# A change to a kernel

A Trainium2 kernel in raw Bass. Each change is traced through the code before it is run; then its result is given, and at the end why.

## The inputs

From the reference program:

~~~python
D_MODEL = 1024
BATCH = 1
SEQ = 1024
DEPTH = 1
DEC_BATCH = 8
DEC_SEQ = 4
PAST_LEN = 8192
PAGE_SIZE = 128
D_MIX = D_MODEL
D_CONV = D_MIX // 2
D_LRU = D_MIX - D_CONV
CONV_GROUPS = 8
LRU_HEADS = 8
LRU_HEAD_DIM = D_LRU // LRU_HEADS
CONV_WIDTH = 31
LRU_CONV_WIDTH = 4
LRU_C = 8.0
D_FF = 2816
D_PLE = 256
D_IN = 2 * D_CONV + 2 * D_LRU
EPS = 1e-6
FFN_RES_WEIGHT = 0.5
kernel_name = "hymba_conformer_rglru_macaron_step"
~~~

The reference program's inputs, by name, type and shape:

~~~text
x_prompt: float32 [1, 1024, 1024]
x_sample: float32 [8, 4, 1024]
cache_conv: float32 [1, 8, 30, 512]
state_lru_conv: float32 [1, 8, 3, 512]
state_lru_h: float32 [1, 8, 512]
p_prompt: float32 [1, 1, 1024, 256]
p_sample: float32 [1, 8, 4, 256]
ffn1_pre_g: float32 [1, 1024]
ffn1_post_g: float32 [1, 1024]
ffn1_w_gu: float32 [1, 1024, 5632]
ffn1_w_down: float32 [1, 2816, 1024]
mix_pre_g: float32 [1, 1024]
mix_post_g: float32 [1, 1024]
w_in: float32 [1, 1024, 2048]
conv_w: float32 [1, 31, 512]
conv_b: float32 [1, 512]
conv_norm_g: float32 [1, 512]
lru_conv_w: float32 [1, 4, 512]
lru_conv_b: float32 [1, 512]
lru_wa: float32 [1, 8, 64, 64]
lru_ba: float32 [1, 512]
lru_wx: float32 [1, 8, 64, 64]
lru_bx: float32 [1, 512]
lru_lambda: float32 [1, 512]
w_out: float32 [1, 1024, 1024]
ffn2_pre_g: float32 [1, 1024]
ffn2_post_g: float32 [1, 1024]
ffn2_w_gu: float32 [1, 1024, 5632]
ffn2_w_down: float32 [1, 2816, 1024]
ple_norm_g: float32 [1, 1024]
ple_w_gate: float32 [1, 1024, 1024]
ple_w_proj: float32 [1, 256, 1024]
ple_post_g: float32 [1, 1024]
~~~

## The kernel

This version passes the check below. Parts that the changes do not touch are left out, as marked.

~~~python
from contextlib import ExitStack
import concourse.bass as bass
from concourse import mybir
F32 = mybir.dt.float32
F32R = mybir.dt.float32r
ALU = mybir.AluOpType
ACT = mybir.ActivationFunctionType
P = 128
D = 1024
KT = D // P
FF = 2816
NJ = 4
PLE = 256
PT = PLE // P
SEQ, NB, DEC = 1024, 8, 4
TOK = SEQ + NB * DEC
NC = 3
C = TOK // NC
LAST = SEQ - 2 * C
CW, LW = 31, 4
CH, LH = CW - 1, LW - 1
BLK = 32
NBLK = 2 * NB + 1 + SEQ // BLK
NOUT = NBLK - 1
CG = 8
CSLOT = BLK // CG
EPS = 1e-6
G = 2
# ... lines 29 to 32 left out
SQ = 3
BANKS = 6
STEP = NC * (2 * G + KT)
# ... lines 36 to 40 left out
for _name, _n in VECTORS:
    ROW[_name] = sum(n for _, n in VECTORS[:len(ROW)])
NROWS = sum(n for _, n in VECTORS)
def ring_plan():
    at, n = {}, 0
# ... lines 46 to 57 left out
    n = at["ffn", 0] + NI * STEP
    for c in range(NC):
        for t in range(4):
            put("vg", c, t)
# ... lines 62 to 76 left out
    n += NI * STEP
    for c in range(NC):
        for q in range(4):
            for t in range(4):
# ... lines 81 to 84 left out
                put("ple", c, q, t)
# ... lines 86 to 91 left out
NORMS = ([("pre1", c, KT) for c in range(NC)]
         + [(n, c, KT) for c in range(NC) for n in ("post1", "pre2")]
         + [("conv", c, NJ) for c in range(NC)]
         + [(n, c, KT) for c in range(NC) for n in ("post2", "pre3")]
         + [(n, c, KT) for c in range(NC) for n in ("post3", "pre4")]
         + [("post4", c, KT) for c in range(NC)])
NORM = {(n, c): i for i, (n, c, _) in enumerate(NORMS)}
TILES = [t for _, _, t in NORMS]
BEHIND = [i for i, (n, _, _) in enumerate(NORMS) if not n.startswith("pre")]
# ... lines 101 to 103 left out
def aux_plan():
    at, n = {}, 0
    first = NORM["conv", 0]
    def norm(i):
        nonlocal n
        at["norm", i], at["spread", i] = n, n + 1
        n += 2
    for i in range(first):
        norm(i)
    for p, slots in enumerate(PAIR_SLOTS):
        for t in slots:
            at["conv", t] = n
# ... lines 116 to 120 left out
    for i in range(first, len(NORMS)):
        norm(i)
    return at
RING, RING_N = ring_plan()
AUX = aux_plan()
WIDE0 = {"ffn1": 0, "mix": 2 * NI, "ffn2": 2 * NI + 8 + 4 * NC, "ple": 4 * NI + 8 + 4 * NC}
N_WIDE = WIDE0["ple"] + 4 * NC
def gate_at(f, i, c):
    if isinstance(i, int) and i == NI - 1:
        return RING["ffn", f] + (4 + KT) * c
    if isinstance(i, int) and i == 0 and f == 0:
        return RING["ffn", f] + 4 * c - KT * (NC - 1 - c)
    if isinstance(i, int) and i == 0 and c == NC - 1:
        return RING["ffn", f] + (4 + KT) * c
    return RING["ffn", f] + 4 * c
# ... lines 136 to 143 left out
def build(nc, a, out):
    ctx = ExitStack()
    with ctx:
        base = (nc.sbuf_base + 63) // 64 * 64
        at = [base]
        def place(name, shape, dt=F32, offset=None):
            size = 4
            for s in shape[1:]:
                size *= s
            if offset is None:
                offset = at[0]
                at[0] += (size + 31) // 32 * 32
            t = nc.alloc_sbuf_tensor_at(name, [P] + list(shape[1:]), dt, offset=offset)
            return t, offset, offset + (size + 31) // 32 * 32
        def tile(name, shape, dt=F32):
            return place(name, shape, dt)[0]
        x_hi = tile("x_hi", [P, KT, TOK], F32R)
        x_lo = tile("x_lo", [P, KT, TOK], F32R)
        w_hi = [tile(f"w_hi{s}", [P, KT * WIDE], F32R) for s in range(2)]
        w_lo = [tile(f"w_lo{s}", [P, KT * WIDE], F32R) for s in range(2)]
        raw = tile("raw", [P, KT * WIDE])
        rstd_pre = tile("rstd_pre", [P, TOK])
        rstd_post, norm_at, _ = place("rstd_post", [P, 2, C])
        ssum = tile("ssum", [P, 2, C])
# ... lines 168 to 174 stand in the diff
        sp = tile("sp", [P, 8, NJ])
        st_out = tile("st_out", [P, NJ, 36])
        pool0 = at[0]
        acc = tile("acc", [P, KT, TOK])
        a_hi = tile("a_hi", [P, G, TOK], F32R)
        a_lo = tile("a_lo", [P, G, TOK], F32R)
        wd_hi, wd_at, _ = place("wd_hi", [P, G * D], F32R)
        wd_lo = tile("wd_lo", [P, G * D], F32R)
        tmp_g, tmp_at, _ = place("tmp_g", [P, 2, C])
        tmp_u = tile("tmp_u", [P, 2, C])
        tmp_s = tile("tmp_s", [P, 2, C])
        tmp_a = tile("tmp_a", [P, 2, C])
        rawd, rawd_at, _ = place("rawd", [P, G * D])
        ffn_end = at[0]
# ... lines 189 to 194 left out
        at[0] = pool0
        y_hi, yh_at, _ = place("y_hi", [P, KT, TOK], F32R)
# ... lines 197 to 199 left out
        gt_last, _, e = place("gt_last", [P, NBLK, BLK], offset=g_at)
# ... lines 201 to 203 left out
        gt_even, _, mix_end = place("gt_even", [P, NBLK, BLK], offset=even_at)
        gt_odd, _, eo = place("gt_odd", [P, NBLK, BLK], offset=yl_at + 6 * row)
        assert eo <= g_at
        assert max(ffn_end, mix_end) <= nc.sbuf_usable_end, (ffn_end, mix_end, nc.sbuf_usable_end)
        zt, _, e = place("zt", [P, SEQ // BLK + NB, BLK], offset=norm_at)
        assert e <= sq_at
        zs = place("zs", [P, NB, BLK], offset=sq_at)[0]
        rev, _, e = place("rev", [P, NJ, 4 * BLK], offset=norm_at)
        assert e <= norm_at + 2 * 4 * C
        toep_mid = place("toep_mid", [P, CG, 2, P], offset=yl_at + 2 * row)[0]
        conv = place("conv", [P, NJ, TOK], offset=yl_at)[0]
        hs = place("hs", [P, NJ, TOK], offset=yl_at + 4 * row)[0]
        gate_raw = place("gate_raw", [P, 2, NJ, P], offset=yl_at + 2 * row)[0]
        ux_p, _, e = place("ux_p", [P, 2, LH + C], offset=yh_at)
        ux_s, _, e = place("ux_s", [P, 2, NB, LH + DEC], offset=e)
        lru_q = place("lru_q", [P, 2, C], offset=e)[0]
        xc_hi, _, e = place("xc_hi", [P, 2, C], F32R, offset=e)
        lru_a = place("lru_a", [P, 2, C], offset=e)[0]
        xc_lo, _, e = place("xc_lo", [P, 2, C], F32R, offset=e)
        gw_hi, _, e = place("gw_hi", [P, 2, NJ, P], F32R, offset=e)
        gw_lo, _, e = place("gw_lo", [P, 2, NJ, P], F32R, offset=e)
        xc, _, e = place("xc", [P, 2, C], offset=e)
        lru_r, _, e = place("lru_r", [P, 2, C], offset=e)
        lru_i, _, e = place("lru_i", [P, 2, C], offset=e)
        toep_first, _, e = place("toep_first", [P, CG, 2, P], offset=e)
        assert e <= yl_at
        glu = place("glu", [P, 2, C], offset=yl_at + 4 * row)[0]
        oc, _, e = place("oc", [P, KT, C], offset=g_at)
        st_stage, _, e = place("st_stage", [P, NJ * P], offset=e)
        ge, _, e = place("ge", [P, 2, C], offset=e)
        assert e <= mix_end
        toep_dram = nc.dram_tensor("toeplitz", (NJ * P, 2, BLK, BLK), F32, kind="Internal").ap()
        ps = ctx.enter_context(nc.psum_tensor("ps", [P, BANKS, 512], F32))
        ps_aux = ctx.enter_context(nc.psum_tensor("ps_aux", [P, 2, 512], F32))
# ... lines 238 to 245 left out
        def rstd_tile(i):
            name, c, _ = NORMS[i]
            if name.startswith("pre"):
# ... lines 249 to 256 left out
        def conv_row(j):
            return conv_mid[:, :] if j == 2 else conv[:, j, :]
        def st_in(j, r0, r1):
            return params[:, 2 * P + 32 * j + r0:2 * P + 32 * j + r1]
        def sem(name):
            return ctx.enter_context(nc.semaphore(name))
# ... lines 263 to 268 left out
        aux_free = sem("aux_free")
# ... lines 270 to 334 left out
        def wide_src(v):
# ... lines 336 to 341 left out
            if v < WIDE0["ple"]:
                v -= WIDE0["ffn2"]
                return gu_src[1][v % 2, v // 2]
            return pg_src[(v - WIDE0["ple"]) % 4]
        def wide_gain(v):
# ... lines 347 to 352 left out
            return "ffn2_pre_g" if v < WIDE0["ple"] else "ple_norm_g"
        def wide_last_use(v):
            if v < WIDE0["mix"] or WIDE0["ffn2"] <= v < WIDE0["ple"]:
# ... lines 356 to 358 left out
                return STEP * i + gate_at(f, i, 2) + 2 + 2 * (v % 2)
            if v < WIDE0["mix"] + 8:
                u = v - WIDE0["mix"]
                return RING["vg", 2, 1 + 2 * u] + 1 if u < 2 else RING["in", u, 2, 1] + 1
# ... lines 363 to 365 left out
            c, q = divmod(v - WIDE0["ple"], 4)
            return RING["ple", c, q, 3] + 1
        @block.sync
        def _(sp_eng):
# ... lines 370 to 416 left out
            def load_toep(t):
# ... lines 418 to 420 left out
                else:
                    eng.wait_ge(aux_full, AUX["conv", t - 2] + 1)
# ... lines 423 to 446 left out
            for dst, r in ((out["lconv_p"][0, 0], 0),
                           (out["lconv_s"][0].rearrange("b w n -> (b w) n"), LH),
                           (out["h_p"][0], LH + NB * LH), (out["h_s"][0], LH + NB * LH + 1)):
                eng.dma_start(dst, st_stage[r:r + dst.shape[0], :]).then_inc(states_out, 16)
# ... lines 451 to 468 left out
            for v in range(WIDE0["ple"] + 2, N_WIDE):
# ... lines 470 to 478 left out
        def _(eng):
            eng.memset(ident[:, :], 0.0).then_inc(const_ready, 1)
            eng.memset(ones[:, :], 1.0).then_inc(const_ready, 1)
# ... lines 482 to 509 left out
            eng.wait_ge(psum_full, RING["ffn", 0] + NI * STEP)
# ... lines 511 to 513 left out
            eng.wait_ge(sq_done, SQ0[NORM["pre2", 2] + 1])
# ... lines 515 to 520 left out
            eng.wait_ge(aux_full, AUX["conv", CSLOT - 1] + 1)
            load_cache(2)
            eng.wait_ge(gt_done, 6)
            zero_blocks(3, 2)
            store_states(2)
            store_states(3)
        @block.tensor
        def _(eng):
            def bank(n, ncols=C):
                if n >= BANKS:
                    eng.wait_ge(psum_free, n - BANKS + 1)
                return ps[:, n % BANKS, 0:ncols]
            def bank_at(base_n, off):
                eng.wait_ge(psum_free, base_n + (off - BANKS + 1))
            def passes(dst, wh, wl, xh, xl, first, last):
# ... lines 536 to 541 stand in the diff
            def tile_product(dst, s, t, c):
                for k in range(KT):
                    wh, wl = wide(s, k, t)
                    mm = passes(dst, wh, wl, x_hi[:, k, cols(c)], x_lo[:, k, cols(c)],
                                k == 0, k == KT - 1)
                mm.then_inc(psum_full, 1)
            def start_products(n0, specs, c):
                dsts = [bank(n0 + i) for i in range(len(specs))]
                for k in range(KT):
                    eng.wait_ge(psum_free, RING["xT", c, k] + 1)
                    for dst, (s, t) in zip(dsts, specs):
                        wh, wl = wide(s, k, t)
                        mm = passes(dst, wh, wl, x_hi[:, k, cols(c)], x_lo[:, k, cols(c)],
                                    k == 0, k == KT - 1)
                        if k == KT - 1:
                            mm.then_inc(psum_full, 1)
            def norm_sum(name, c):
                i = NORM[name, c]
                n = AUX["norm", i]
                eng.wait_ge(add_done, ADD0[i + 1])
                if n >= 2:
                    eng.wait_ge(aux_free, n - 1)
                for q in range(3):
                    t0 = min(P * q, C - P)
                    mm = eng.matmul(ps_aux[:, n % 2, q:q + 1], ssum[:, i % 2, t0:t0 + P],
                                    ones[:, 0:1], start=True, stop=True)
                mm.then_inc(aux_full, 1)
            def norm_spread(name, c):
                i = NORM[name, c]
                n = AUX["spread", i]
                eng.wait_ge(inv_done, i + 1)
                eng.wait_ge(aux_free, n - 1)
                for q in range(3):
                    w = min(P, C - P * q)
                    mm = eng.matmul(ps_aux[:, n % 2, P * q:P * q + w],
                                    std[:, 4 + q:5 + q].broadcast_to([P, P]), ident[:, P - w:P],
                                    start=True, stop=True)
                mm.then_inc(aux_full, 1)
            def down_products(f, i, c):
                Q, off = NI * NC * G * f, down_at(f, i, c)
                eng.wait_ge(a_lo_done, i * (NC * G) + (Q + 2 * c + 2))
                for m in range(KT):
                    bank_at(i * STEP, off + m)
                    dst = ps[:, (off + m) % BANKS, 0:C]
                    for t in range(G):
                        sl = slice(t * D + m * P, t * D + m * P + P)
                        mm = passes(dst, wd_hi[:, sl], wd_lo[:, sl], a_hi[:, t, cols(c)],
                                    a_lo[:, t, cols(c)], t == 0, t == G - 1)
                    mm.then_inc(psum_full, 1)
            SPECS = [(0, 0), (0, 1), (1, 0), (1, 1)]
            def gate_products(f, i, c, hook=None):
                for t, (s, h) in enumerate(SPECS):
                    if c == 0 and h == 0:
                        wide_ready(f, i, s)
                    off = gate_at(f, i, c) + t
                    bank_at(i * STEP, off)
                    tile_product(ps[:, off % BANKS, 0:C], s, h, c)
                    if hook:
                        hook(c, t)
            def wide_ready(f, i, s):
                eng.wait_ge(wide_lo, i * 4 + (2 * WIDE0[f"ffn{f + 1}"] + 2 * (s + 1)))
            def down_ready(f, i):
                eng.wait_ge(down_lo, i + (NI * f + 1))
            def ffn_step(f, i):
                for c in range(NC):
                    gate_products(f, i, c)
                down_ready(f, i)
                for c in range(NC):
                    down_products(f, i, c)
            def ffn_first(f, x0, hook):
                for c in range(NC):
                    eng.wait_ge(x_lo_done, x0 + PAIRS * (c + 1))
                    gate_products(f, 0, c, hook)
# ... lines 615 to 623 stand in the diff
                for c in range(NC):
                    def hook(c, t):
                        if c == 1:
                            if t == 1:
                                norm_sum(post, 0)
                            if t == 2:
# ... lines 630 to 635 stand in the diff
                                norm_sum(post, 1)
                            if t == 3:
                                norm_spread(post, 1)
# ... lines 639 to 648 stand in the diff
                        norm_sum(post, 2)
                    if n == 3:
                        norm_spread(post, 2)
                return hook
            def to_features(src, n, c, k):
                dst = bank(n)
                for q in range(3):
                    w = min(P, C - P * q)
                    mm = eng.transpose(dst[:, P * q:P * q + w],
                                       src(3 * c + q)[0:w, k * P:k * P + P], ident[0:w, 0:w])
                mm.then_inc(psum_full, 1)
            eng.wait_ge(const_ready, 4)
            for c in range(NC):
                eng.wait_ge(x_read[c], 48 + 16 * (c == 2))
                for k in range(KT):
                    to_features(piece, RING["xT", c, k], c, k)
                if c == 0:
                    eng.wait_ge(rows_in, 16 * (len(VECTORS) + 3))
                    dst = bank(RING["params"], 512)
                    eng.transpose(dst[:, 0:NROWS], rows[0:NROWS, 0:P], ident[0:NROWS, 0:NROWS])
                    eng.transpose(dst[:, P:P + CW * NJ], rows[0:CW * NJ, P:2 * P],
                                  ident[0:CW * NJ, 0:CW * NJ])
                    for j in range(NJ):
# ... lines 672 to 677 stand in the diff
                if c == 0:
                    eng.wait_ge(wide_lo, 4)
                start_products(gate_at(0, 0, c) + 2, SPECS[2:3], c)
                norm_spread("pre1", c)
                start_products(gate_at(0, 0, c) + 3, SPECS[3:], c)
            down_ready(0, 0)
            for c in range(NC):
                down_products(0, 0, c)
            with eng.Fori(1, NI - 1) as i:
# ... lines 687 to 694 stand in the diff
                        eng.wait_ge(wide_lo, 2 * (WIDE0["mix"] + 2))
                    tile_product(bank(RING["vg", c, n]), n // 2, n % 2, c)
                    behind(4 * c + n)
                    if (c, n) == (2, 1):
                        norm_sum("pre2", 2)
                    if (c, n) == (2, 2):
                        norm_spread("pre2", 2)
            def lru_gates(x):
                j, c, t = lru_tile(x)
                for g, which in enumerate("ri"):
                    n = AUX[which, x]
                    eng.wait_ge(aux_free, n - 1)
                    passes(ps_aux[:, n % 2, 0:C], gw_hi[:, g, j, :], gw_lo[:, g, j, :],
                           xc_hi[:, x % 2, :], xc_lo[:, x % 2, :], True, True
                           ).then_inc(aux_full, 1)
            def in_unit(u, behind=None):
                eng.wait_ge(wide_lo, 2 * (WIDE0["mix"] + u + 1))
                for c in range(NC):
                    for t in range(2):
                        tile_product(bank(RING["in", u, c, t]), u % 2, t, c)
                        if behind:
                            behind(2 * c + t)
            def conv_slot(t):
                j, s = divmod(t, CSLOT)
                n = AUX["conv", t]
                eng.wait_ge(aux_free, n - 1)
# ... lines 721 to 724 left out
                for cc in range(CG):
                    dst = ps_aux[:, n % 2, cc * NOUT:cc * NOUT + NOUT]
                    for back in range(2):
                        mm = eng.matmul(dst, toep(t)[:, cc, back, :],
# ... lines 729 to 731 left out
            in_unit(2)
            in_unit(3)
            for p, slots in enumerate(PAIR_SLOTS):
                u, c = 4 + p // NC, p % NC
                if c == 0:
                    eng.wait_ge(wide_lo, 2 * (WIDE0["mix"] + u + 1))
                for t in range(2):
                    tile_product(bank(RING["in", u, c, t]), u % 2, t, c)
                for slot in slots:
                    conv_slot(slot)
                if p == 0:
                    eng.wait_ge(gw_lo_done, 1)
                eng.wait_ge(xc_lo_done, p + 1)
                for x in (2 * p, 2 * p + 1):
# ... lines 746 to 753 stand in the diff
            n = RING["state"]
            eng.wait_ge(psum_free, n - BANKS + 1)
            for j in range(NJ):
                mm = eng.transpose(ps[0:36, n % BANKS, j * P:j * P + P], st_out[:, j, :], ident[:, :])
            mm.then_inc(psum_full, 1)
            in_unit(7, lambda n: gelu_hook(n + 6))
            def out_unit(c, q):
                v = WIDE0["mix"] + 8 + 4 * c + q
                eng.wait_ge(wide_lo, 2 * (v + 1))
                if q == 0:
                    eng.wait_ge(yc_lo_done, NJ * (c + 1))
                    eng.wait_ge(yb_lo_done, 8 + 2 * c)
                for t in range(2):
                    dst = bank(RING["wout", c, 2 * q + t])
                    for k in range(KT):
                        wh, wl = wide(v % 2, k, t)
                        mm = passes(dst, wh, wl, y_hi[:, k, cols(c)], y_lo[:, k, cols(c)],
                                    k == 0, k == KT - 1)
                    mm.then_inc(psum_full, 1)
                    out_norms(c, 2 * q + t)
            def out_norms(c, n):
                if c == 0:
                    if n == 0:
# ... lines 777 to 782 stand in the diff
                        norm_spread("pre3", c - 2)
                    norm_sum("post2", c - 1)
                if n == 3:
                    norm_spread("post2", c - 1)
            for c in range(NC):
                for q in range(4):
                    out_unit(c, q)
            def hook(c, n):
                if c == 0:
                    out_norms(3, n)
            ffn_first(1, 3 * PAIRS, hook)
            with eng.Fori(1, NI - 1) as i:
                ffn_step(1, i)
            ffn_last(1, "post3", "pre4")
# ... lines 797 to 805 stand in the diff
                if q == 0:
                    eng.wait_ge(x_lo_done, 6 * PAIRS + PAIRS * (c + 1))
# ... lines 808 to 813 stand in the diff
                    behind(1)
                if (c, q) == (0, 0):
                    eng.wait_ge(down_lo, 2 * NI + 1)
                    eng.wait_ge(psum_free, RING["pT", 2, 1] + 1)
                for t in range(2):
                    dst = bank(RING["ple", c, q, 2 + t])
                    for k in range(PT):
                        sl = slice(k * D + (2 * q + t) * P, k * D + (2 * q + t) * P + P)
                        mm = passes(dst, wd_hi[:, sl], wd_lo[:, sl], a_hi[:, k, cols(c)],
                                    a_lo[:, k, cols(c)], k == 0, k == PT - 1)
                    mm.then_inc(psum_full, 1)
            def to_tokens(c):
                for q in range(3):
                    w = min(P, C - P * q)
                    for half in range(2):
                        n = RING["yT", c, 2 * q + half]
                        eng.wait_ge(psum_free, n - BANKS + 1)
                        for k in range(4):
                            kk = 4 * half + k
                            eng.wait_ge(y_fin, PAIRS * c + kk // 2 + 1)
                            mm = eng.transpose(ps[0:w, n % BANKS, k * P:k * P + P],
                                               acc[:, kk, C * c + P * q:C * c + P * q + w],
                                               ident[:, :])
                        mm.then_inc(psum_full, 1)
            for q in range(4):
                ple_unit(0, q)
            ple_unit(1, 0)
            ple_unit(1, 1)
            ple_unit(1, 2)
            norm_sum("pre4", 2)
            ple_unit(1, 3)
            norm_spread("pre4", 2)
            norm_sum("post4", 0)
# ... lines 847 to 857 stand in the diff
            to_tokens(2)
        @block.scalar
        def _(eng):
            own = [0]
            def done(ins):
                own[0] += 1
                ins.then_inc(act_own, 1)
                eng.wait_ge(act_own, own[0])
            def split_half(v, h, s=None, gain=None, last_use=None):
                if s is None:
                    s, gain = v % 2, wide_gain(v)
                if last_use is None and v >= 2:
                    last_use = wide_last_use(v - 2)
                if last_use is not None and h == 0:
                    eng.wait_ge(psum_full, last_use)
# ... lines 873 to 889 left out
            def square(i, m, src, src_sem=None, count=None, offset=0.0):
                if src_sem is not None:
                    eng.wait_ge(src_sem, count)
                if m == 0:
                    if i > 1:
                        eng.wait_ge(aux_full, AUX["norm", i - 2] + 1)
                    dst = ssum[:, i % 2, :]
                else:
# ... lines 898 to 900 left out
                    dst = sq[:, n % SQ, :]
                eng.activation(dst, src, ACT.Square, bias=offset).then_inc(sq_done, 1)
            def root(name, c):
                i = NORM[name, c]
                n = AUX["norm", i]
# ... lines 906 to 908 left out
                eng.activation(std[:, 0:3], ps_aux[:, n % 2, 0:3], ACT.Sqrt,
                               scale=1.0 / (P * TILES[i]), bias=eps_t[:, :]).then_inc(aux_free, 1)
            def spread(name, c):
                i = NORM[name, c]
                n = AUX["spread", i]
                eng.wait_ge(aux_full, n + 1)
                eng.activation(rstd_tile(i), ps_aux[:, n % 2, 0:C], ACT.Copy).then_inc(aux_free, 1)
            def squares(name, c, src, sem_, count0):
                i = NORM[name, c]
                for m in range(TILES[i]):
                    square(i, m, src(m), sem_, count0 + m + 1)
            def apply_pair(name, c, x0, src, q):
                i = NORM[name, c]
# ... lines 922 to 926 left out
            def silu(f, i, c, h):
                R, Q = RING["ffn", f], NI * NC * G * f
                q, n = NC * G * i + (Q + 2 * c + h), STEP * i + (gate_at(f, i, c) + h)
# ... lines 930 to 933 left out
            def hidden_hi(f, i, c, h):
                R, Q = RING["ffn", f], NI * NC * G * f
                eng.wait_ge(prod_done, NC * G * i + (Q + 2 * c + h + 1))
                if not isinstance(i, int) or i:
                    eng.wait_ge(psum_full, STEP * i + (R - STEP + 4 * NC + KT * (c + 1)))
# ... lines 939 to 957 left out
            def halves(f, i):
                def next_half(s, h):
# ... lines 960 to 962 left out
                    else:
                        split_half(i * 2 + (V + 2 + s), h, s, f"ffn{f + 1}_pre_g",
                                   i * STEP + (gate_at(f, i, 2) + 2 + 2 * s))
                return next_half
            def down_hi_part(f, i):
                split_down(i + NI * f, None if isinstance(i, int) and i == 0
                           else i * STEP + RING["ffn", f])
# ... lines 970 to 976 left out
            def down_squares(f, post, c):
                for m in range(KT):
                    square(NORM[post, c], m, acc_tile(c, m)[:, 0, :], psum_free,
                           (NI - 1) * STEP + down_at(f, NI - 1, c) + m + 1)
            def ffn_last(f, post, pre, x0):
                i = NI - 1
                for c in range(NC):
                    def hook(at):
                        if c == 0 and at == "g0":
                            down_hi_part(f, i)
                        if c == 1 and at == "g1":
                            root(post, 0)
                            if f == 0:
                                eng.wait_ge(taps_out, 16 * 2 * NJ)
                            spread(post, 0)
                        if c == 2 and at == "u0":
                            root(pre, 0)
                            spread(pre, 0)
                            root(post, 1)
                            spread(post, 1)
                    hidden_chunk(f, i, c, halves(f, i), hook)
                    for q in range(4 if c else 0):
                        apply_pair(pre, c - 1, x0, acc_tile, q)
                        if c == 2 and q > 1:
                            halves(f, i)(1, q - 2)
                    if (f, c) != (1, 2):
                        down_squares(f, post, c)
# ... lines 1004 to 1014 left out
            for c in range(NC):
                for k in range(KT):
                    n = RING["xT", c, k]
                    eng.wait_ge(psum_full, n + 1)
                    eng.activation(x_hi[:, k, cols(c)], ps[:, n % BANKS, 0:C], ACT.Copy)
                    square(NORM["pre1", c], k, ps[:, n % BANKS, 0:C])
# ... lines 1021 to 1042 left out
            ffn_last(0, "post1", "pre2", 0)
            def p_to_features():
                for c in range(NC):
                    for k in range(PT):
                        n = RING["pT", c, k]
                        eng.wait_ge(psum_full, n + 1)
                        eng.activation(a_hi[:, k, cols(c)], ps[:, n % BANKS, 0:C], ACT.Copy
# ... lines 1050 to 1054 left out
            def glu_batch(c):
                for t in range(2):
                    sigmoid_glu(2 * c + t, RING["vg", c, 2 + t])
            root("pre2", 1)
            spread("pre2", 1)
            root("post1", 2)
            spread("post1", 2)
            glu_batch(0)
            for q in range(4):
                apply_pair("pre2", 2, 0, acc_tile, q)
            glu_batch(1)
            root("pre2", 2)
            spread("pre2", 2)
# ... lines 1068 to 1072 left out
            def conv_evict(t):
                j, s = divmod(t, CSLOT)
                n = AUX["conv", t]
# ... lines 1076 to 1078 left out
                src = ps_aux[:, n % 2, 0:CG * NOUT].rearrange("p (cc m) -> p m cc", cc=CG)
                eng.activation(zt[:, 0:SEQ // BLK, CG * s:CG * s + CG], src[:, 2 * NB:NOUT, :],
                               ACT.Copy)
                eng.activation(zt[:, SEQ // BLK:, CG * s:CG * s + CG], src[:, 0:2 * NB:2, :],
                               ACT.Copy).then_inc(aux_free, 1)
# ... lines 1084 to 1093 left out
            def lru_gates(p):
                if p:
                    eng.wait_ge(scan_done, 2 * p)
                for x in (2 * p, 2 * p + 1):
                    j, t = lru_tile(x)[0], x % 2
                    for which, dst, bias in (("r", lru_r, "lru_ba"), ("i", lru_i, "lru_bx")):
                        n = AUX[which, x]
                        eng.wait_ge(aux_full, n + 1)
                        eng.activation(dst[:, t, :], ps_aux[:, n % 2, 0:C], ACT.Sigmoid,
                                       bias=vec(bias, j)).then_inc(aux_free, 1)
            def lru_decay(p):
                for x in (2 * p, 2 * p + 1):
                    j, t = lru_tile(x)[0], x % 2
                    eng.wait_ge(aux_free, AUX["r", x] + 1)
# ... lines 1108 to 1134 left out
            def yb_hi(n):
                j, c, t = lru_tile(n)
                eng.wait_ge(yb_done, n + 1)
                if n == 0:
                    eng.wait_ge(aux_full, AUX["i", 11] + 1)
                eng.activation(y_hi[:, NJ + j, cols(c)], ge[:, n % 2, :], ACT.Copy
                               ).then_inc(yb_hi_done, 1)
            def conv_squares(c):
                for j in range(NJ):
                    square(NORM["conv", c], j, conv_row(j)[:, cols(c)], conv_back, 2 * NJ,
# ... lines 1145 to 1153 left out
            for n in range(12):
# ... lines 1155 to 1164 left out
                if part == 3:
                    root("conv", c)
                if part == 0 and c:
                    spread("conv", c - 1)
# ... lines 1169 to 1171 left out
            spread("conv", 2)
            conv_silu(2)
            def oc_copy(c, m):
# ... lines 1175 to 1180 left out
                eng.activation(oc_tile(c, m)[:, 0, :], ps[:, n % BANKS, 0:C], ACT.Copy
                               ).then_inc(psum_free, 1)
            def behind_out(c, m):
                if m == 1 and c > 1:
                    root("pre3", c - 2)
                if m == 2:
                    if c > 1:
                        spread("pre3", c - 2)
# ... lines 1189 to 1191 left out
                for q in {4: (0,), 5: (1,), 7: (2, 3)}.get(m, ()):
                    apply_pair("pre3", c - 1, 3 * PAIRS, oc_tile, q)
            for c in range(NC):
# ... lines 1195 to 1200 left out
                for m in range(KT):
                    square(NORM["post2", c], m, oc_tile(c, m)[:, 0, :], psum_free,
                           RING["wout", c, m] + 1)
            def hook(c, at):
# ... lines 1205 to 1207 left out
                if c < 2 and at == "lo":
                    for q in (2 * c, 2 * c + 1):
                        apply_pair("pre3", 2, 3 * PAIRS, oc_tile, q)
                if (c, at) == (1, "lo"):
                    root("pre3", 2)
                    spread("pre3", 2)
# ... lines 1214 to 1216 left out
            ffn_last(1, "post3", "pre4", 6 * PAIRS)
            def gate_unit(c, q, hook=None):
                for t in range(2):
                    eng.wait_ge(psum_free, RING["ple", c, q, t] + 1)
# ... lines 1221 to 1224 left out
                v = WIDE0["ple"] + 4 * c + q + 2
                if v < N_WIDE:
                    split_wide(v)
            def z_squares(c):
                i = NORM["post4", c]
                for m in range(KT):
                    square(i, m, acc[:, m, cols(c)], psum_free,
                           RING["ple", c, m // 2, 2 + m % 2] + 1)
            def stage_out(c):
                for q in range(3):
# ... lines 1235 to 1237 left out
                    for half in range(2):
# ... lines 1239 to 1242 left out
                        eng.activation(y_stage[0:w, n % 2, 512 * half:512 * half + 512],
                                       ps[0:w, k % BANKS, :], ACT.Copy).then_inc(psum_free, 1)
            split_down(2 * NI, RING["ffn", 1] + NI * STEP)
            gate_unit(0, 0, p_to_features)
            root("pre4", 1)
            down_squares(1, "post3", 2)
            gate_unit(0, 1, lambda: spread("pre4", 1))
            root("post3", 2)
            spread("post3", 2)
            for q in range(4):
                apply_pair("pre4", 2, 6 * PAIRS, acc_tile, q)
# ... lines 1254 to 1256 left out
            root("pre4", 2)
            gate_unit(1, 3)
            spread("pre4", 2)
            root("post4", 0)
            gate_unit(2, 0)
            spread("post4", 0)
            z_squares(1)
            gate_unit(2, 1)
            root("post4", 1)
            gate_unit(2, 2)
            stage_out(0)
            spread("post4", 1)
            gate_unit(2, 3)
            z_squares(2)
            root("post4", 2)
            spread("post4", 2)
# ... lines 1273 to 1275 left out
        def _(eng):
# ... lines 1277 to 1284 left out
            def bank(n):
                eng.wait_ge(psum_full, n + 1)
                return ps[:, n % BANKS, 0:C]
            def bank_at(reg, n):
                eng.wait_ge(psum_full, reg + (n + 1))
                return ps[:, n % BANKS, 0:C]
# ... lines 1291 to 1324 left out
            def add_squares(name, c):
                i = NORM[name, c]
                for m in range(1, TILES[i]):
                    add_square(i, m)
            def invert(name, c):
                i = NORM[name, c]
                eng.wait_ge(aux_free, AUX["norm", i] + 1)
                if i:
                    eng.wait_ge(aux_full, AUX["spread", i - 1] + 1)
                eng.reciprocal(std[:, 4:7], std[:, 0:3]).then_inc(inv_done, 1)
            def rstd(name, c):
                i = NORM[name, c]
                eng.wait_ge(aux_free, AUX["spread", i] + 1)
                return rstd_tile(i)
            def apply_pair(post, c, x0, src, gain, pre, q):
                r, m, two = rstd(post, c), 2 * q, src(c, 2 * q, 2)
# ... lines 1341 to 1349 left out
                eng.tensor_tensor(two, two, f32(x_lo[:, m:m + 2, cols(c)]), ALU.add
                                  ).then_inc(x_new if pre else y_fin, 1)
                for p in ((q - 1, q) if q == 3 else (q - 1,)):
                    if pre and p >= 0:
# ... lines 1354 to 1357 left out
                        for k in (2 * p, 2 * p + 1):
                            if k:
                                add_square(NORM[pre, c], k)
            def scaled(f, i, c, h, up):
                R, Q = RING["ffn", f], NI * NC * G * f
                q, off = NC * G * i + (Q + 2 * c + h), gate_at(f, i, c) + 2 * up + h
                src = bank_at(i * STEP, off)
# ... lines 1365 to 1368 left out
            def hidden(f, i, c, h):
                R, Q = RING["ffn", f], NI * NC * G * f
                q, n = NC * G * i + (Q + 2 * c + h), STEP * i + (gate_at(f, i, c) + 2 + h)
# ... lines 1372 to 1382 left out
            def hidden_chunk(f, i, c, next_tile, hook=None):
                hook = hook or (lambda at: None)
                if isinstance(i, int) and i == 0:
                    rstd(f"pre{1 + 2 * f}", c)
# ... lines 1387 to 1415 left out
            def down(f, i, c, m):
                off = down_at(f, i, c) + m
                src = bank_at(i * STEP, off)
# ... lines 1419 to 1421 left out
                before = down_at(f, None, c) + m - STEP
                eng.wait_ge(psum_free, STEP * i + (before + 1))
# ... lines 1424 to 1444 left out
            def ffn_last(f, post, pre, x0):
                i = NI - 1
                for c in range(NC):
                    def pair(q):
                        if c:
                            apply_pair(post, c - 1, x0, acc_tile, half_gain(f), pre, q)
                    def hook(at):
                        if c == 0 and at == "g0":
                            split_down(i + NI * f)
                        if c and at == "g1":
                            invert(*((post, 0) if c == 1 else (pre, 0)))
                        if c == 2 and at == "u0":
                            invert(post, 1)
# ... lines 1458 to 1467 left out
                    if (f, c) != (1, 2):
                        add_squares(post, c)
            def p_to_features():
                for c in range(NC):
                    for k in range(PT):
                        n = RING["pT", c, k]
                        eng.wait_ge(pt_hi, PT * c + k + 1)
                        eng.tensor_tensor(a_lo[:, k, cols(c)], ps[:, n % BANKS, 0:C],
                                          f32(a_hi[:, k, cols(c)]), ALU.subtract
                                          ).then_inc(psum_free, 1)
            def vectors():
                eng.wait_ge(psum_full, RING["params"] + 1)
                src = ps[:, RING["params"] % BANKS, :]
# ... lines 1481 to 1515 left out
            for c in range(NC):
                i = NORM["pre1", c]
                for k in range(KT):
                    n = RING["xT", c, k]
                    eng.wait_ge(sq_done, SQ0[i] + k + 1)
                    eng.tensor_tensor(x_lo[:, k, cols(c)], ps[:, n % BANKS, 0:C],
# ... lines 1522 to 1538 left out
            ffn_last(0, "post1", "pre2", 0)
# ... lines 1540 to 1554 left out
            def value(n, c, j):
                put_g(c, j, bank(n), rstd("pre2", c))
            def glu_gate(n, c, j):
                b = glu_n[0] % 2
                src = bank(n)
                if glu_n[0] >= 2:
                    eng.wait_ge(glu_done, glu_n[0] - 1)
                eng.tensor_tensor(glu[:, b, :], src, rstd("pre2", c), ALU.mult
                                  ).then_inc(psum_free, 1)
                glu_n[0] += 1
            def glu_mult(k, c, j):
                eng.wait_ge(sig_done, k + 1)
                w = parts(c)
                dst = gsrc[j % 2][:, C * c:C * c + w]
                ins = eng.tensor_tensor(dst, dst, glu[:, k % 2, 0:w], ALU.mult)
                if c == 2:
                    dst = new_tokens(j)
                    ins = eng.tensor_tensor(
                        dst, dst, glu[:, k % 2, w:C].rearrange("p (b t) -> p b t", b=NB), ALU.mult)
                ins.then_inc(glu_done, 1)
            def vg_chunk(c, hook=None):
                for t in range(4):
                    if t < 2:
                        value(RING["vg", c, t], c, t)
                    else:
                        glu_gate(RING["vg", c, t], c, t - 2)
                    if hook:
                        hook(t)
                for j in range(2):
                    eng.wait_ge(psum_free, RING["vg", c, j] + 1)
                    glu_mult(2 * c + j, c, j)
            def last_pair(q):
                apply_pair("post1", 2, 0, acc_tile, half_gain(0), "pre2", q)
            def hook(t):
                if t == 1:
                    invert("pre2", 1)
                if t == 2:
                    invert("post1", 2)
            eng.wait_ge(psum_full, RING["vg", 0, 0] + 1)
# ... lines 1594 to 1599 left out
            invert("pre2", 2)
            vg_chunk(2, lambda t: t == 1 and split_wide(WIDE0["mix"] + 2))
            eng.wait_ge(psum_full, RING["ffn", 0] + NI * STEP)
            eng.memset(gate_raw[:, :, :, :], 0.0).then_inc(gate_zero, 1)
            def to_blocks(j):
                eng.wait_ge(glu_done, 6 * (j // 2 + 1))
                if j == 2:
                    eng.wait_ge(aux_full, AUX["conv", CSLOT - 1] + 1)
# ... lines 1608 to 1616 left out
            def to_channels(j):
                eng.wait_ge(aux_free, AUX["conv", CSLOT * j + CSLOT - 1] + 1)
# ... lines 1619 to 1641 left out
            def lru_front(x):
# ... lines 1643 to 1653 left out
                src = bank(RING["in", 4 + x // 6, c, t])
                r = rstd("pre2", c)
# ... lines 1656 to 1665 left out
                for tap in range(LW):
# ... lines 1667 to 1673 left out
                    for dst, s_ in pieces:
                        if tap == 0:
                            ins = eng.tensor_scalar(dst, s_, wt, vec("lru_conv_b", j), ALU.mult,
                                                    ALU.add)
                        else:
                            ins = eng.scalar_tensor_tensor(dst, s_, wt, dst, ALU.mult, ALU.add)
# ... lines 1680 to 1693 left out
            def lru_input(p):
                eng.wait_ge(aux_free, AUX["i", 2 * p + 1] + 1)
# ... lines 1696 to 1751 left out
            def gelu_in(n):
                j, c, t = lru_tile(n)
                src = bank(RING["in", 6 + n // 6, c, t])
                if n >= 2:
                    eng.wait_ge(yb_lo_done, n - 1)
                eng.tensor_tensor(ge[:, n % 2, :], src, rstd("pre2", c), ALU.mult
# ... lines 1758 to 1770 left out
            def conv_scale(c):
                r = rstd("conv", c)
# ... lines 1773 to 1783 left out
            for n in range(12):
# ... lines 1785 to 1787 left out
                if n == 6:
# ... lines 1789 to 1791 left out
                    eng.tensor_copy(st_stage[0:36, :], ps[0:36, k % BANKS, :]).then_inc(psum_free, 1)
# ... lines 1793 to 1797 left out
                if part == 1:
                    for j in range(1, NJ):
                        add_square(NORM["conv", c], j)
                if part == 3:
                    invert("conv", c)
# ... lines 1803 to 1813 left out
            def out_pair(c, q):
                apply_pair("post2", c, 3 * PAIRS, oc_tile, mix_gain, "pre3", q)
            for c in range(NC):
                for q in range(4):
                    split_wide(WIDE0["mix"] + 8 + 4 * c + q + 2)
                    if c > 1 and q == 0:
                        invert("pre3", c - 2)
# ... lines 1821 to 1827 left out
            def hook(c, at):
                if (c, at) == (0, "g1"):
                    invert("pre3", 1)
# ... lines 1831 to 1836 left out
            for c in range(NC):
# ... lines 1838 to 1840 left out
                if c == 1:
                    for d in range(2):
# ... lines 1843 to 1846 left out
                        if d == 0:
                            invert("pre3", 2)
# ... lines 1849 to 1853 left out
            ffn_last(1, "post3", "pre4", 6 * PAIRS)
            split_down(2 * NI)
            def ple_unit(c, q):
                for t in range(2):
                    src = bank(RING["ple", c, q, t])
                    eng.tensor_tensor(acc[:, 2 * q + t, cols(c)], src, rstd("pre4", c), ALU.mult
# ... lines 1860 to 1862 left out
                for t in range(2):
                    n = 8 * c + 2 * q + t
                    src = bank(RING["ple", c, q, 2 + t])
# ... lines 1866 to 1868 left out
                v = WIDE0["ple"] + 4 * c + q + 2
                if v < N_WIDE:
                    split_wide(v)
            def finish(c, q):
                apply_pair("post4", c, None, acc_tile, lambda m: vec("ple_post_g", m), None, q)
            ple_unit(0, 0)
            invert("pre4", 1)
            add_squares("post3", 2)
            ple_unit(0, 1)
            invert("post3", 2)
            for q in range(4):
                apply_pair("post3", 2, 6 * PAIRS, acc_tile, half_gain(1), "pre4", q)
                ple_unit(*divmod(q + 2, 4))
            add_squares("post4", 0)
            ple_unit(1, 2)
            invert("pre4", 2)
            ple_unit(1, 3)
            invert("post4", 0)
# ... lines 1887 to 1889 left out
            add_squares("post4", 1)
            ple_unit(2, 1)
            invert("post4", 1)
# ... lines 1893 to 1895 left out
            eng.wait_ge(psum_free, RING["ple", 2, 3, 0])
# ... lines 1897 to 1899 left out
            add_squares("post4", 2)
            invert("post4", 2)
# ... lines 1902 to 1935 left out
~~~

## The check

Each version is built for the chip and then run in the instruction-level simulator with its race detector on. The run must end, and the outputs must be finite and agree with the reference within bounds. A version can fail by a data race, a semaphore race, a deadlock, NaN or inf, wrong values, a read of memory that it has not written, or a refusal by the build. The simulator fills memory that was never written with NaN and refuses most reads of bytes that still belong to an earlier tile.

## Change 1, to the kernel above

~~~diff
--- before.py
+++ after.py
@@ -168,7 +168,8 @@
         std = tile("std", [P, 8])
         sq, sq_at, _ = place("sq", [P, SQ, C])
         ident = tile("ident", [P, P])
-        ones = tile("ones", [P, P])
+        ones, ones_at, _ = place("ones", [P, P])
+        ones_r = place("ones_r", [P, P], F32R, offset=ones_at)[0]
         params = tile("params", [P, 3 * P])
         half_g = tile("half_g", [P, 2 * KT])
         eps_t = tile("eps_t", [P, 1])
@@ -536,6 +537,10 @@
                 eng.matmul(dst, wl, xh, start=first, stop=False)
                 eng.matmul(dst, wh, xl, start=False, stop=False)
                 return eng.matmul(dst, wh, xh, start=False, stop=last)
+            def keep_busy(n):
+                for _ in range(n):
+                    eng.matmul(ps_aux[:, 0, 3 * P:4 * P], ones_r[:, :], ones_r[:, :],
+                               start=True, stop=True)
             def wide(s, k, t):
                 sl = slice(k * WIDE + t * P, k * WIDE + t * P + P)
                 return w_hi[s][:, sl], w_lo[s][:, sl]
@@ -615,9 +620,11 @@
                     if c == 1:
                         down_ready(f, 0)
                         down_products(f, 0, 0)
+                        keep_busy(110)
                         norm_sum("pre3", 2)
                         down_products(f, 0, 1)
                         norm_spread("pre3", 2)
+                keep_busy(18)
                 down_products(f, 0, 2)
             def ffn_last(f, post, pre):
                 i = NI - 1
@@ -630,6 +637,7 @@
                                 norm_spread(post, 0)
                         if c == 2:
                             if t == 1:
+                                keep_busy(60)
                                 norm_sum(pre, 0)
                             if t == 2:
                                 norm_spread(pre, 0)
@@ -639,10 +647,13 @@
                     gate_products(f, i, c, hook)
                     if c == 0:
                         down_ready(f, i)
+                    if c < 2:
+                        keep_busy(18)
                     down_products(f, i, c)
-            def norms_behind(post, pre):
+            def norms_behind(post, pre, busy):
                 def hook(n):
                     if n == 1:
+                        keep_busy(busy)
                         norm_sum(pre, 1)
                     if n == 2:
                         norm_spread(pre, 1)
@@ -672,6 +683,7 @@
                         mm = eng.transpose(dst[:, 2 * P + 32 * j:2 * P + 32 * j + 32],
                                            st_rows[0:32, j * P:j * P + P], ident[0:32, 0:32])
                     mm.then_inc(psum_full, 1)
+                    keep_busy(40)
                     eng.wait_ge(wide_lo, 2)
                 start_products(gate_at(0, 0, c), SPECS[:2], c)
                 norm_sum("pre1", c)
@@ -687,8 +699,10 @@
                 ffn_step(0, i)
             ffn_last(0, "post1", "pre2")
             eng.wait_ge(wide_lo, 2 * (WIDE0["mix"] + 1))
-            behind = norms_behind("post1", "pre2")
+            behind = norms_behind("post1", "pre2", 150)
             for c in range(NC):
+                if c == 2:
+                    keep_busy(60)
                 eng.wait_ge(x_lo_done, PAIRS * (c + 1))
                 for n in range(4):
                     if (c, n) == (0, 2):
@@ -746,8 +760,12 @@
                     lru_gates(x)
             def gelu_hook(n):
                 if n % 4 == 3:
+                    if n == 3:
+                        keep_busy(50)
                     norm_sum("conv", n // 4)
                 if n % 4 == 0 and n:
+                    if n == 8:
+                        keep_busy(60)
                     norm_spread("conv", n // 4 - 1)
             in_unit(6, gelu_hook)
             eng.wait_ge(scan_done, 12)
@@ -777,6 +795,7 @@
                         norm_spread("conv", 2)
                     return
                 if c > 1 and n == 1:
+                    keep_busy((100, 150)[c - 2])
                     norm_sum("pre3", c - 2)
                 if n == 2:
                     if c > 1:
@@ -797,9 +816,11 @@
             def p_to_features():
                 eng.wait_ge(p_read, 16 * 10)
                 for c in range(NC):
+                    if c == 2:
+                        keep_busy(90)
                     for k in range(PT):
                         to_features(lambda i: p_in[:, i, :], RING["pT", c, k], c, k)
-            behind = norms_behind("post3", "pre4")
+            behind = norms_behind("post3", "pre4", 0)
             def ple_unit(c, q):
                 v = WIDE0["ple"] + 4 * c + q
                 eng.wait_ge(wide_lo, 2 * (v + 1))
@@ -808,6 +829,8 @@
                 for t in range(2):
                     tile_product(bank(RING["ple", c, q, t]), v % 2, t, c)
                     if (c, t) == (0, 0) and q in (1, 2):
+                        if q == 1:
+                            keep_busy(30)
                         behind(1 + q)
                 if (c, q) == (0, 0):
                     p_to_features()
@@ -847,11 +870,13 @@
             ple_unit(2, 0)
             norm_spread("post4", 0)
             ple_unit(2, 1)
+            keep_busy(40)
             norm_sum("post4", 1)
             ple_unit(2, 2)
             to_tokens(0)
             norm_spread("post4", 1)
             ple_unit(2, 3)
+            keep_busy(80)
             norm_sum("post4", 2)
             norm_spread("post4", 2)
             to_tokens(1)
~~~

### Trace

1. Hunks in order.
 - `ones` becomes a `place`; `ones_r` is an F32R name at the same offset.
 - `keep_busy(n)`: n matmuls into `ps_aux[:, 0, 384:512]` (aux bank 0), with no wait and no increment.
 - `ffn_first`: 110 before `norm_sum("pre3", 2)`, 18 before `down_products(f, 0, 2)`.
 - `ffn_last`: 60 before `norm_sum(pre, 0)`; 18 before the down products of c = 0 and 1.
 - `norms_behind`: `busy` (150 or 0) before `norm_sum(pre, 1)`.
 - Prologue: 40 after the parameter transposes.
 - vg loop: 60 at c == 2.
 - `gelu_hook`: 50 before `norm_sum("conv", 0)`; 60 at n == 8 before `norm_spread("conv", 1)`.
 - `out_norms`: 100 or 150 before `norm_sum("pre3", c - 2)`.
 - PLE: 90 in `p_to_features`; 30 at (c, q, t) = (0, 1, 0) before `behind(2)`; 40 and 80 before the post4 sums.

2. Space. `tile` called `place` and returned element 0, so the size of `ones` is the same. `ones_r` passes an offset, so `at[0]` does not move. SBUF does not grow.

3. Operands. 128 output columns of fp32 are 512 bytes, inside one 2 KiB bank. Both inputs are F32R, 128 by 128, from SBUF. The bytes are written by `eng.memset(ones[:, :], 1.0)` under the F32 name, and nothing printed writes under `ones_r`. The PE passes `eng.wait_ge(const_ready, 4)` before its first dummy, as it does before `norm_sum`'s read of `ones`. The value 1.0 needs no rounding. The Trainium skill does not say whether a builder demands an F32R producer for an F32R operand; that stays a small open risk.

4. Do dummies overwrite live values? C = 1056/3 = 352, so spreads and gates use columns 0:352. NBLK = 16+1+32 = 49, NOUT = 48, CG*NOUT = 384, so conv uses 0:384. Columns 384:512 are free. `start=True` clears the bank's written bits but not its data. Every dummy call sits between finished groups on the PE, never inside an open accumulation, so no partial sum is lost. Values stay right byte by byte.

5. Bytes are not the whole rule. The Trainium skill's PSUM page says a TensorE write and a ScalarE read of one bank and quadrant at once collide even at disjoint columns, and asks for semaphore guards per bank. So each dummy group needs the last reader of aux bank 0 finished first.

6. Which slots are bank 0? `norm(i)` puts the sum at n and the spread at n+1, from n = 0, so sums are even (bank 0) and spreads odd (bank 1). `NORM["conv", 0]` = 3+6 = 9, so slots 0..17 precede the middle. The middle holds 4*4 = 16 conv slots and 12*2 = 24 gates, 40 in all, and conv norms start at 58, again even. Lines 116 to 120 are left out; the count of 40 rests on the named slots.

7. A dummy after a `norm_spread`: that call waited `inv_done >= i+1`. `invert` waited `aux_free >= AUX["norm", i] + 1`, which ScalarE's `root` increments on finishing its bank 0 read. Bank 0 is then quiet, and the spread being read is in bank 1. Checked places:
 - `ffn_last` c = 0, after the pre spread of chunk 2; c = 1, after spread(post, 0); the 60 at c = 2, likewise.
 - `busy` = 150, after spread(post, 1); vg c == 2, after spread(post, 2).
 - `out_norms`, after spread(post2, c-2); `ffn_first` 110, after spread(post2, 2), and 18, after spread(pre3, 2).
 - `p_to_features`, after spread(post3, 1); 40 and 80, after spread(post4, 0) and spread(post4, 1).
 The prologue's 40 precede slot 0. All of these are ordered by `inv_done` or have no earlier reader.

8. `gelu_hook(3)`: the last aux work is `lru_gates(11)`, with r in slot 56 (bank 0) and i in slot 57. The wait before slot 57 is `aux_free >= 56`, which covers slots 0..55 only. The sigmoid that reads slot 56 raises `aux_free` to 57. `norm_sum("conv", 0)` waits for exactly `aux_free >= 57`, but the 50 dummies are issued before that wait. Do the four tiles in between close it? `bank` waits on `psum_free` for tiles six back, at most in(5,1,1), freed by VectorE's `lru_front(9)`. `scan_done >= 12` comes only after `in_unit(6)`. `wide_lo` for unit 6 depends on hidden placement. No printed line orders the slot 56 read, although those tiles leave it much time.

9. `gelu_hook(8)`: `norm_sum("conv", 1)` ran at n = 7 in slot 60, bank 0. At n = 8 the PE does one tile, in(7,1,0), then 60 dummies into bank 0, and only then `norm_spread("conv", 1)` with its `inv_done` wait. ScalarE's `root("conv", 1)` reads `ps_aux[:, 0, 0:3]` after `aux_full >= 61`. The tile's ring wait reaches six slots back; if the ring goes in6, state, in7, that is in(6,1,1), freed by `gelu_in(3)`. ScalarE runs `root` at part 3 of its loop, later than that work. The wait that would close it, `inv_done`, stands behind the dummies. This one is open.

10. `ple_unit(0, 1)`: `behind(1)` ran `norm_sum(pre4, 1)` (bank 0) in unit (0, 0). At q == 1 come 30 dummies, then `behind(2)`, which begins with `norm_spread(pre4, 1)`. ScalarE reads that sum in `root("pre4", 1)` after `gate_unit(0, 0, p_to_features)`. The PE's waits in between are `down_lo`, `psum_free` over pT and nearby ring tiles, and `wide_lo` for v = ple+1, whose halves are split before unit (0, 0)'s `split_wide(v)` of ple+2. None needs `root` to be done. Same fault.

11. Deadlock: dummies neither wait nor increment, so no counter shifts. Semaphore counts are unchanged.

12. Weighing. Values, space and counters hold. The first unordered place in program order is step 8; steps 9 and 10 are stronger, since the dummies fill the very interval in which ScalarE reads bank 0. The likely result is a PSUM bank conflict between TensorE writes and ScalarE reads. What remains for a pass is a detector that compares only bytes, because the columns are disjoint, or ordering from unseen lines.

Verdict before the run: it fails with a data race (chance of passing: 36 in 100).

### Result

The version read memory that it had not written, or went out of bounds.

~~~text
RuntimeError: Attempt to read data for sbuf tensor ones_r_63 (id: 20) accessed memory that's potentially conflicting with
  - ones_62 (line 156, 
~~~

## Trying a fix

The message says that a read through `ones_r_63` (id 20) touched bytes conflicting with `ones_62`. Line 156, which it gives for the latter before it is cut, is the `alloc_sbuf_tensor_at` call in `place`. The change put both names at `ones_at`. Only `eng.memset(ones[:, :], 1.0)` writes there, so the bytes still belong to `ones` when `keep_busy` reads `ones_r`; `const_ready` orders time, not ownership. Step 3 excused this. The repair must read the bytes under their writer's name. A write through `ones_r` instead would turn the conflict onto `norm_sum`'s read of `ones`. A separate 512-byte tile may not fit: with `WIDE` likely 256, the FFN tiles take about 212544 of about 212,800 bytes. The dummies therefore take `ones` itself, and the alias goes. No other printed line reads `ones_r`.

~~~diff
--- before.py
+++ after.py
@@ -169,6 +169,5 @@
         sq, sq_at, _ = place("sq", [P, SQ, C])
         ident = tile("ident", [P, P])
-        ones, ones_at, _ = place("ones", [P, P])
-        ones_r = place("ones_r", [P, P], F32R, offset=ones_at)[0]
+        ones = tile("ones", [P, P])
         params = tile("params", [P, 3 * P])
         half_g = tile("half_g", [P, 2 * KT])
@@ -540,5 +539,5 @@
             def keep_busy(n):
                 for _ in range(n):
-                    eng.matmul(ps_aux[:, 0, 3 * P:4 * P], ones_r[:, :], ones_r[:, :],
+                    eng.matmul(ps_aux[:, 0, 3 * P:4 * P], ones[:, :], ones[:, :],
                                start=True, stop=True)
             def wide(s, k, t):
~~~

The dummies now read fp32 `ones` under the name that wrote it, after `const_ready` reached 4, as `norm_sum` already does. Space and semaphore counts equal those before the change, and columns 384:512 hold no live value. The remaining risk is the order in steps 8 to 10: dummies may write aux bank 0 while ScalarE reads it. A detector that compares bytes lets that pass; one that compares banks would stop the run. Chance of passing: 77 in 100.

The patched version failed with a data race.

~~~text
PsumBankConflict: PSUM bank conflict (core 0): PE WRITE(ps_aux) and the earlier Activation READ(ps_aux) both use PSUM bank 6, partitions 0-31, and nothing orders them: the earlier instruction is Activation instruction #624 and engine PE is only synchronized with Activation instructions through #623. Two engines may not access one 2048-byte PSUM bank within the same 32-partition quadrant at the same time, reads included and whether or not their bytes overlap (here partitions 0-127 on Activation and 0-127 on PE): the bank is one single-ported RAM per partition and the hardware does not arbitrate. On trn2 the NEFF runs to completion and NRT reports TRAINIUM_NC_ERROR_TYPE_PSUM_COLLISION (NRT_EXEC_COMPLETED_WITH_ERR, code 1004), a colliding read can return corrupted data and a colliding Activation or DVE write is mostly dropped; measured for every pairing of a PE write, an Activation read or write and a DVE read or write in one block, clean across quadrants and across banks. Order the two with a semaphore wait, or put them on different banks. (neuron-cc's scheduler fences such pairs, in a
~~~

### A second try, on top of the first

The first fault is gone: the dummies read `ones`, and the bank conflict it hid now shows. `ps` has six banks, so bank 6 is bank 0 of `ps_aux`. The numbers fit step 8. `lru_gates(11)` waits for `aux_free` 56 before slot 57, covering slot 55's sigmoid, likely Activation #623. The next instruction reads slot 56, likely #624, while the 50 dummies precede `norm_sum`'s wait for 57. That wait must precede them. Steps 9 and 10 show the same slip: dummies sit between a sum and its spread while `root` reads bank 0. Waiting for `root` would empty the gap they fill, so they move to bank 1. Its last reader, the preceding spread, is finished once `aux_free` reaches the sum's slot number, 60 for ("conv", 1).

~~~diff
--- before.py
+++ after.py
@@ -537,7 +537,7 @@
                 eng.matmul(dst, wh, xl, start=False, stop=False)
                 return eng.matmul(dst, wh, xh, start=False, stop=last)
-            def keep_busy(n):
+            def keep_busy(n, b=0):
                 for _ in range(n):
-                    eng.matmul(ps_aux[:, 0, 3 * P:4 * P], ones[:, :], ones[:, :],
+                    eng.matmul(ps_aux[:, b, 3 * P:4 * P], ones[:, :], ones[:, :],
                                start=True, stop=True)
             def wide(s, k, t):
@@ -761,9 +761,11 @@
                 if n % 4 == 3:
                     if n == 3:
+                        eng.wait_ge(aux_free, AUX["norm", NORM["conv", 0]] - 1)
                         keep_busy(50)
                     norm_sum("conv", n // 4)
                 if n % 4 == 0 and n:
                     if n == 8:
-                        keep_busy(60)
+                        eng.wait_ge(aux_free, AUX["norm", NORM["conv", 1]])
+                        keep_busy(60, 1)
                     norm_spread("conv", n // 4 - 1)
             in_unit(6, gelu_hook)
@@ -830,5 +832,6 @@
                     if (c, t) == (0, 0) and q in (1, 2):
                         if q == 1:
-                            keep_busy(30)
+                            eng.wait_ge(aux_free, AUX["norm", NORM["pre4", 1]])
+                            keep_busy(30, 1)
                         behind(1 + q)
                 if (c, q) == (0, 0):
~~~

Each of the three groups now waits for the last ScalarE reader of its bank. Every waited count is reached by reads of slots that the PE has already filled, and the following `norm_sum` or `norm_spread` needs those reads anyway, so no cycle forms. Columns 384:512 of bank 1 hold no live value. The other groups follow a spread whose `inv_done` wait covers `root`. The risk left is an unseen reader or an order in the left-out lines. Chance of passing: 88 in 100.

The patched version passed the check.

The run confirms that the last patch passes, not that each hunk was needed: no run tested the step 9 and 10 hunks alone, and the patched version was not run on a chip. The patch cures both faults but gives up the F32R operands. "The other groups follow a spread" is false for the prologue's 40, which precede slot 0. Reading #623 and #624 as slots 55 and 56 was a guess, and the slot numbers themselves rest on the left-out lines 116 to 120.

## Why change 1 failed

The ownership rule comes from the message and the stated check: most reads, under another name, of bytes that still belong to an earlier tensor are refused. Before the change `ones` had one name, written and read. For this fault only the checker objects: on a chip the address already holds 1.0, and `const_ready` orders the read.

The second rule is in the Trainium skill's page on PSUM: a TensorE write and a ScalarE read of one bank and quadrant need an order, disjoint columns or not, and the hardware does not arbitrate. Before the change `norm_sum` and `norm_spread` wrote `ps_aux`, from slot 2 on, only behind their own `aux_free` waits. The dummies came ahead of those waits.

The trace in hindsight. Step 3 had the cause in hand: "nothing printed writes under `ones_r`". It then kept only a doubt about an F32R producer. The two `place` calls, the single memset and the stated rule showed the refusal before the run. Step 12 therefore ranked the wrong fault first; the `ones_r` read comes in the prologue, long before any place in steps 8 to 10.

Those steps recount correctly, and step 12's doubt about a detector that compares only bytes is settled: it compares banks. The first try named that risk and left it in. The run stopped at one conflict, so the places of steps 9 and 10 were not reported separately. The patched version orders all three groups.

To carry over. When a change adds a second tensor at an existing offset to get another dtype, find a write under the new name before its first read. If only the old name is written, this checker refuses most such reads. When it adds PSUM writes, look for the wait before them that covers the last accesses, reads and writes, by other engines in the same bank and quadrants, even where the columns are free.
